# A change to a kernel

A Trainium2 kernel in raw Bass. Each change is traced through the code before it is run; then its result is given, and at the end why.

## The inputs

From the reference program:

~~~python
D_MODEL = 1024
BATCH = 1
SEQ = 1024
DEPTH = 1
DEC_BATCH = 8
DEC_SEQ = 4
PAST_LEN = 1024
PAGE_SIZE = 128
MLA_HEADS = 8
MLA_NOPE = 64
MLA_ROPE = 32
MLA_V = 64
MLA_Q_LORA = 256
MLA_KV_LORA = 128
MLA_SCALE = (MLA_NOPE + MLA_ROPE) ** -0.5
Q_BLOCK = 128
RET_HEADS = 4
RET_DK = 128
RET_DV = 128
RET_CHUNK = 128
N_EXPERTS = 64
N_GROUPS = 8
TOPK_GROUPS = 4
TOP_K = 6
EXPERT_FF = 256
SHARED_FF = 256
ROUTED_SCALE = 2.5
MOE_BLOCK = 128
ROPE_BASE = 10000.0
LN_EPS = 1e-5
RMS_EPS = 1e-6
DEEPNORM_ALPHA = (2 * DEPTH) ** 0.25
DEEPNORM_BETA = (8 * DEPTH) ** -0.25
IN_SPLITS = (MLA_Q_LORA, MLA_KV_LORA, MLA_ROPE, RET_HEADS * RET_DK, RET_HEADS * RET_DK,
             RET_HEADS * RET_DV, RET_HEADS * RET_DV, D_MODEL, D_MODEL)
IN_WIDTH = sum(IN_SPLITS)
kernel_name = 'hybrid_mla_retention_moe_deepnorm_step'
~~~

The reference program's inputs, by name, type and shape:

~~~text
x_prompt: float32 [1, 1024, 1024]
x_sample: float32 [8, 4, 1024]
cache_ckv: float32 [80, 128, 128]
cache_krope: float32 [80, 128, 32]
state_ret: float32 [8, 4, 128, 128]
page_table: int32 [8, 8]
w_in: float32 [1024, 4512]
q_norm_g: float32 [256]
w_q_up: float32 [256, 768]
kv_norm_g: float32 [128]
w_uk: float32 [128, 512]
w_uv: float32 [128, 512]
ret_gn_g: float32 [512]
w_mla_o: float32 [512, 1024]
w_ret_o: float32 [512, 1024]
w_out: float32 [1024, 1024]
ln1_g: float32 [1024]
ln1_b: float32 [1024]
w_router: float32 [1024, 64]
router_bias: float32 [64]
w_exp_gate: float32 [64, 1024, 256]
w_exp_up: float32 [64, 1024, 256]
w_exp_down: float32 [64, 256, 1024]
w_sh_gate: float32 [1024, 256]
w_sh_up: float32 [1024, 256]
w_sh_down: float32 [256, 1024]
ln2_g: float32 [1024]
ln2_b: float32 [1024]
~~~

## The kernel

This version passes the check below. Parts that the changes do not touch are left out, as marked.

~~~python
from contextlib import ExitStack
import concourse.bass as bass
from concourse import mybir
ALU = mybir.AluOpType
ACT = mybir.ActivationFunctionType
F32 = mybir.dt.float32
F32R = mybir.dt.float32r
I32 = mybir.dt.int32
BF16 = mybir.dt.bfloat16
U32 = mybir.dt.uint32
AX = mybir.AxisListType
P = 128
D = 1024
KD = D // P
NT = 9
TOK = NT * P
# ... lines 17 to 20 left out
XT = 1056
TC = XT // 3
QL, KVL, ROPE, NOPE, VD, HEADS = 256, 128, 32, 64, 64, 8
HALF = ROPE // 2
S = 1024
# ... lines 26 to 28 left out
NE, TOPK, FF = 64, 6, 256
# ... lines 30 to 44 left out
def project(nc, passed, banks, x_hi, x_lo, gw_sb, gw_in, gates, rot, rot_in, a_rot, ident, id_in, a_ident, xT, w_in, w_gate, proj):
    with ExitStack() as ctx:
# ... lines 47 to 133 left out
        def _(pe):
# ... lines 135 to 157 left out
            for c in range(2):
                for k in range(KD):
                    for i, (w, x) in enumerate(((gw_hi, x_hi), (gw_hi, x_lo), (gw_lo, x_hi))):
                        mm = nc.tensor.matmul(gate_ps[c][:, 0:TC], w[:, 0, k, :], x[:, k, c * TC:(c + 1) * TC], start=k == 0 and i == 0, stop=k == KD - 1 and i == 2)
# ... lines 162 to 242 left out
                    elif j == 9:
                        evac_short(act, s_.copy, 1, short_act, r)
                    elif j == 13 and not last:
                        round_weights(0, r * 16 + 32)
                    elif j in (5, 7) and last:
                        n = (j - 5) // 2
                        act.wait_ge(gw_in[n], 16)
                        s_.copy(gw_hi[:, n], gw_sb[:, n]).then_inc(gw_rounded, 1)
                evac(act, s_.copy, 1, free_by_act, act_out, r, between)
            with act.Fori(0, NCHUNK // 2 - 1) as r:
                body(r)
            body(NCHUNK // 2 - 1, last=True)
            s_.activation(warm[:], warm[:], ACT.Sigmoid).then_inc(warmed, 1)
def attention(nc, passed, banks, cq_at, mixT, oT, pages, early, ident, ckv, krp, nxt, a, proj, retT, gateT):
    with ExitStack() as ctx:
        sb = lambda n, s, d=F32: ctx.enter_context(nc.sbuf_tensor("t_" + n, s, d))
        sem = lambda n: nc.alloc_semaphore("t_" + n)
        GS = DB // 2
        qg = sb("qg", [P, 2])
        ckvT = sb("ckvT", [P, XT])
        wuv = sb("wuv", [P, HEADS * VD])
        qT = sb("qT", [P, HEADS, XT])
        kT = sb("kT", [P, HEADS, S])
        sums = sb("sums", [P, HEADS, 8])
        rinv = sb("rinv", [P, HEADS, 8])
        rb = sb("rb", [P, 4, 2, VD])
        krs = sb("krs", [ROPE, NS])
        qlat = sb("qlat", [P, DB, HEADS, DQ])
        qrs = sb("qrs", [ROPE, DB, HEADS, DQ])
        bd = sb("bd", [P, 2, P])
        mask = sb("mask", [P, P])
        smask = sb("smask", [P, 2, NS])
        nmax = sb("nmax", [P, 2, 2])
        rec = sb("rec", [P, 512])
        prob = sb("prob", [P, 2, S + NS])
        st_s = sb("st_s", [P, 2, 8])
        s_new = sb("s_new", [P, NS])
        olat_n = sb("olat_n", [P, KVL])
        olat = sb("olat", [P, HEADS, DB, DQ])
        ptab = sb("ptab", [1, DB * 8], I32)
        turned = sb("turned", [P, 16, 512])
        turned_flat = turned[:].rearrange("p a b -> p (a b)")
        cq = nc.alloc_sbuf_tensor_at("t_cq", [P, NT, QL], F32, offset=cq_at)
        rt = turned_flat[:, NT * (QL + KVL):NT * (QL + KVL) + 4 * TC].rearrange("p (a s c) -> p a s c", a=2, s=2)
        pTs = early[:, 0:8 * P].rearrange("p (j n) -> p j n", n=P)
        pTs_new = early[0:NS, 9 * P:10 * P]
        page_both = pages[:, 0:8192].rearrange("p (s j c) -> p s j c", s=GS, j=8)
        page_kvT, page_kv = page_both[:, :, :, 0:P], page_both[:, :, :, P:2 * P]
        page_krT = pages[:, 8192:9216]
        cqT = pages[:, 0:2 * XT].rearrange("p (k t) -> p k t", k=2)
        cos4 = pages[:, 2112:2112 + XT]
        sin4 = pages[:, 3168:3168 + XT]
        w_q = pages[:, 4224:6272].rearrange("p (k b n) -> p k b n", k=2, b=8)
        w_uk = pages[:, 6272:6784]
        wukT = pages[0:NOPE, 6784:7808].rearrange("p (h n) -> p h n", h=HEADS)
# ... lines 298 to 308 stand in the diff
        pv = proj.rearrange("(t p) n -> p t n", p=P)
        PARTS = ((0, 512), (512, 512), (S, NS))
        CONSTS = 3
        short = lambda p: [((2 * p, 2 * p + 1), i) for i in range(4)]
        long = lambda p: [((2 * p + r,), i) for i in range(4, 8) for r in range(2)]
        ITEMS = short(0) + long(0) + short(1) + long(1)[0:2] + [("s", 0)] + long(1)[2:] + short(2) + long(2) + short(3) + long(3)[0:2] + [("s", 1)] + long(3)[2:]
        S_FREE = (2, 6)
        M = len(ITEMS)
        is_s = lambda m: ITEMS[m][0] == "s"
        at_s = [ITEMS.index(("s", g)) for g in range(2)]
        ends_half = lambda m: not is_s(m) and ITEMS[m][0][-1] % 2 == 1 and ITEMS[m][1] in (3, 7)
        half_of = lambda m: (ITEMS[m][0][0] // 2, ITEMS[m][1] // 4)
        n_groups = lambda m: 3 if is_s(m) else 2
        first = [sum(n_groups(j) + ends_half(j) for j in range(m)) for m in range(M + 1)]
        after = lambda m: first[m] + n_groups(m)
        ends = [m for m in range(M) if ends_half(m)]
        by_act = [g != 1 for m in range(M) for g in range(n_groups(m) + ends_half(m))]
        acts = lambda n: sum(by_act[:n])
        dves = lambda n: n - acts(n)
        tiles_to = lambda m: sum(1 for j in range(m) if not is_s(j))
        def bank(j):
            return pS[:, j, :] if j < 4 else pT[:, j - 4, :] if j < 6 else pO[:, j - 6, :]
        def blocks(m, g):
            if is_s(m):
                return [(4 * g + j, P) for j in range(4)] if g < 2 else [(8, NS)]
            if ITEMS[m][1] < 4:
                return [(4 * g + j, P) for j in range(ITEMS[m][1] + 1)]
            return [(4 * g + j, P) for j in range(min(4, ITEMS[m][1] + 1 - 4 * g))]
        def turned_at(m, g):
            n = len(blocks(m, g))
            if is_s(m):
                return pTs[:, 4 * g:4 * g + 4, :] if g < 2 else pTs_new
            i = ITEMS[m][1]
            q0 = (i % 4) * P
            base = 0 if i < 4 else 8 * (ITEMS[m][0][0] % 2)
            return turned[:, base + 4 * g:base + 4 * g + n, q0:q0 + P]
        def turned_from(m, g):
            n, b = len(blocks(m, g)), (first[m] + g) % 2
            if is_s(m) and g == 2:
                return pT[0:NS, b, 0:P]
            return pT[:, b, 0:n * P].rearrange("p (b n) -> p b n", n=P)
        @block.sync
        def _(sp):
            sp.dma_start(w_uk, a["w_uk"]).then_inc(w_uk_in, 16)
            sp.dma_start(wuv[:], a["w_uv"]).then_inc(w_kv_in, 16)
            sp.dma_start(qg[:], a["q_norm_gT"]).then_inc(const_in, 16)
            sp.dma_start(w_q.rearrange("p k b n -> p (k b n)"), a["w_q_ext"]).then_inc(w_in_s, 16)
            sp.dma_start(cos4, a["rope_q"][0]).then_inc(w_in_s, 16)
            sp.dma_start(sin4, a["rope_q"][1]).then_inc(w_in_s, 16)
            sp.dma_start(wukT, a["w_ukT_h"].rearrange("h p n -> p h n")).then_inc(w_in_s, 16)
            sp.dma_start(mask[:], a["causal"]).then_inc(const_in, 16)
            sp.dma_start(smask[:], a["causal_s"]).then_inc(const_in, 16)
            sp.dma_start(ptab[:], a["page_table"].rearrange("(o b) j -> o (b j)", o=1)).then_inc(ptab_in, 16)
            sp.wait_ge(ptab_in, 16)
            def page_of(g, s, j):
                n = (g * GS + s) * 8 + j
                return bass.ds(sp.value_load(ptab[0:1, n:n + 1], min_val=0, max_val=N_PHYS - 1), 1)
            def load_rope(one, s, j):
                sp.dma_start(page_krT[ROPE * s:ROPE * (s + 1), j * P:(j + 1) * P], a["cache_kropeT"][one].rearrange("a p c -> p (a c)")).then_inc(kvT_in, 16)
            for s in range(GS):
                for j in range(8):
                    load_rope(page_of(0, s, j), s, j)
            def load_pages(g):
                for s in range(GS):
                    for j in range(8):
                        n = (g * GS + s) * 8 + j
                        one = page_of(g, s, j)
                        if n == 0:
                            sp.wait_ge(r_mul, 12)
                            sp.sem_inc(passed, 1)
                            sp.wait_ge(n_ok, 24)
                            sp.sem_inc(passed, 1)
                            sp.wait_ge(ql_mm, 1)
                            sp.sem_inc(passed, 1)
                        if g and s == 0 and j == 0:
                            sp.wait_ge(s_done, at_s[0] + 1)
                            sp.sem_inc(passed, 1)
                            sp.wait_ge(sv_done, 1)
                            sp.sem_inc(passed, 1)
# ... lines 388 to 393 stand in the diff
            sp.wait_ge(s_done, at_s[1] + 1)
            sp.wait_ge(sv_done, 2)
            for j in range(2):
                sp.dma_start(w_raw[:, j], a["w_mix"][j]).then_inc(w_in[j], 16)
            for k in range(4):
                sp.dma_start(r_raw[:, k], retT[k * P:(k + 1) * P, :]).then_inc(r_in, 16)
            for s in range(2):
                sp.dma_start(sg[:, s], gateT[D * s:D * s + P, :]).then_inc(sg_in, 16)
        @block.gpsimd
        def _(pool):
            g = nc.gpsimd
            g.memset(bd[:], 0.0).then_inc(bd_clear, 1)
            pool.wait_ge(bd_clear, 1)
            pool.wait_ge(krT_ok, 2)
            g.tensor_copy(kT[64:96, 1:HEADS, :], kT[64:96, 0:1, :].broadcast_to([32, HEADS - 1, S])).then_inc(kr_spread, 1)
            pool.wait_ge(kr_spread, 1)
            pool.wait_ge(bd_clear, 1)
            pool.wait_ge(qrs_ok, 1)
            for b in range(DB):
                s = b % GS
                if b:
                    pool.wait_ge(bd_ok, b)
                g.tensor_copy(bd[ROPE * s:ROPE * (s + 1), b // GS, 32 * s:32 * s + 32], qrs[:, b].rearrange("p h q -> p (h q)")).then_inc(bd_ok, 1)
            pool.wait_ge(bd_ok, DB)
            for n, m in enumerate(ends):
                p, c = half_of(m)
                if n:
                    pool.wait_ge(pt_done, after(ends[n - 1]) + 1)
                pool.wait_ge(rinv_ok, n + 1)
                g.tensor_copy(rb[:], rinv[:, 2 * p:2 * p + 2, 4 * c:4 * c + 4].rearrange("p r j -> p j r").unsqueeze(3).broadcast_to([P, 4, 2, VD])).then_inc(rb_ok, 1)
        @block.vector
        def _(dve):
            v = nc.vector
            for u in range(8):
                p, c = u // 2, u % 2
                dve.wait_ge(k_mm, u + 1)
                v.tensor_copy(kT[0:64, 2 * p + 1, c * 512:(c + 1) * 512], bank(u % 8)[64:P]).then_inc(k_dve, 1)
            for t in range(1, 8, 2):
                dve.wait_ge(v_mm, t + 1)
                v.tensor_copy(v_all[:, t, :], bank(t % 8)).then_inc(v_dve, 1)
            def turned_parts(x):
                c, r = x // 2, x % 2
                at = slice(c * TC, (c + 1) * TC)
                dve.wait_ge(r_ok, 4 * max(x - 1, 0))
                if x == 0:
                    dve.wait_ge(w_in_s, 64)
                for s, tab in enumerate((cos4, sin4)):
                    dve.wait_ge(r_mm, 2 * x + s + 1)
                    v.tensor_tensor(rt[:, x % 2, s], bank(4 + 2 * r + s)[:, 0:TC], tab[:, at], ALU.mult).then_inc(r_mul, 1)
            def turned_sum(x):
                c, r = x // 2, x % 2
                at = slice(c * TC, (c + 1) * TC)
                dve.wait_ge(r_mul, 2 * x + 2)
# ... lines 447 to 459 stand in the diff
            def slot(m, n):
                return pS[:, 2 * (m % 2):2 * (m % 2) + 2, :].rearrange("p a b -> p (a b)")[:, 0:n]
            def softmax_max(m):
                dve.wait_ge(s_done, m + 1)
                if is_s(m):
                    g = ITEMS[m][1]
                    col = lambda i: st_s[:, g, i:i + 1]
                    v.tensor_tensor(s_new[:], pO[:, 1, 256:256 + NS], smask[:, g, :], ALU.add).then_inc(smax, 1)
                    v.tensor_reduce(col(0), slot(m, S), AX.X, ALU.max, negate=True).then_inc(smax, 1)
                    dve.wait_ge(smax, 4 * g + 2)
                    v.tensor_reduce(col(1), s_new[:], AX.X, ALU.max, negate=True).then_inc(smax, 1)
                    dve.wait_ge(smax, 4 * g + 3)
                    v.tensor_tensor(col(2), col(0), col(1), ALU.min).then_inc(smax, 1)
                    dve.wait_ge(smax, 4 * g + 4)
                    dve.sem_inc(max_done, 1)
                    return
                heads, i = ITEMS[m]
                h = len(heads)
                s = slot(m, S).rearrange("p (h n) -> p h n", h=h)
                own = s[:, :, i * P:(i + 1) * P]
                v.tensor_tensor(own, own, mask[:].unsqueeze(1).broadcast_to([P, h, P]), ALU.add).then_inc(masked, 1)
                dve.wait_ge(masked, tiles_to(m) + 1)
                dve.wait_ge(exp_done, max(m - 1, 0))
                v.tensor_reduce(nmax[:, m % 2, 0:h], s[:, :, 0:(i + 1) * P], AX.X, ALU.max, negate=True).then_inc(max_done, 1)
            def evac_dve(m):
                for g in range(n_groups(m)):
                    if not by_act[first[m] + g]:
                        dve.wait_ge(pt_done, first[m] + g + 1)
                        v.tensor_copy(turned_at(m, g), turned_from(m, g)).then_inc(pt_dve, 1)
            def inverted(m):
                p, c = half_of(m)
                dve.wait_ge(exp_done, m + 1)
                v.reciprocal(rinv[:, 2 * p:2 * p + 2, 4 * c:4 * c + 4], sums[:, 2 * p:2 * p + 2, 4 * c:4 * c + 4]).then_inc(rinv_ok, 1)
            def normalise(m):
                p, c = half_of(m)
                dve.wait_ge(o_done, ends.index(m) + 1)
                dve.wait_ge(pt_act, acts(after(m) + 1))
                v.tensor_tensor(oT[:, p, 512 * c:512 * (c + 1)], pO[:, c, :], rec[:], ALU.mult).then_inc(o_ok, 1)
            def sample_sums(g):
                col = lambda i: st_s[:, g, i:i + 1]
                dve.wait_ge(exp_done, at_s[g] + 1)
                v.tensor_tensor(col(5), col(3), col(4), ALU.add).then_inc(ssum, 1)
                dve.wait_ge(ssum, 2 * g + 1)
                v.reciprocal(col(6), col(5)).then_inc(ssum, 1)
            def sample_out(g):
                dve.wait_ge(sv_done, g + 1)
                dve.wait_ge(ssum, 2 * g + 2)
                v.tensor_scalar(olat_n[:], pO[:, 1, 0:KVL], st_s[:, g, 6:7], None, ALU.mult).then_inc(on_ok, 1)
# ... lines 508 to 521 stand in the diff
                if m >= 2 and ends_half(m - 2):
                    normalise(m - 2)
                for g in range(2):
                    if m == at_s[g]:
                        sample_sums(g)
                    if m == at_s[g] + 2:
                        sample_out(g)
            normalise(M - 1)
            dve.wait_ge(os_done, 1)
            for r in range(2):
                v.tensor_copy(oT[VD * r:VD * (r + 1), :, S:XT], pO[0:64, 0, 0:HEADS * NS].rearrange("p (k r n) -> p k r n", r=2, n=NS)[:, :, r, :]).then_inc(os_ok, 1)
        @block.scalar
        def _(act):
            s_ = nc.scalar
            for g, (lo, w) in enumerate(PARTS):
                s_.copy(ckvT[:, lo:lo + w], bank(2 + g)[:, 0:w]).then_inc(ckvT_ok, 1)
            for g, (lo, w) in enumerate(PARTS):
                dst = kT[64:96, 0, lo:lo + w] if g < 2 else krs[:]
                s_.copy(dst, bank(5 + g)[64:96, 0:w]).then_inc(krT_ok, 1)
            for u in range(8):
                p, c = u // 2, u % 2
                act.wait_ge(k_mm, u + 1)
                s_.copy(kT[0:64, 2 * p, c * 512:(c + 1) * 512], bank(u % 8)[0:64]).then_inc(k_act, 1)
            for t in range(0, 8, 2):
                act.wait_ge(v_mm, t + 1)
                s_.copy(v_all[:, t, :], bank(t % 8)).then_inc(v_act, 1)
            act.wait_ge(const_in, 16 * CONSTS)
            for u in range(6):
                arr, (lo, w) = u // 3, PARTS[u % 3]
                act.wait_ge(cq_T, u + 1)
                s_.activation(cqT[:, arr, lo:lo + w], bank(u % 8)[:, 0:w], ACT.Copy, scale=qg[:, arr:arr + 1]).then_inc(cqT_ok, 1)
            for c in range(3):
                at = slice(c * TC, (c + 1) * TC)
                for p in range(4):
                    act.wait_ge(n_mm, 4 * c + p + 1)
                    for r in range(2):
                        s_.activation(qT[0:64, 2 * p + r, at], bank(p)[64 * r:64 * r + 64, 0:TC], ACT.Copy, scale=SCALE).then_inc(n_ok, 1)
            def slot(m, n):
                return pS[:, 2 * (m % 2):2 * (m % 2) + 2, :].rearrange("p a b -> p (a b)")[:, 0:n]
            def expo(m):
# ... lines 562 to 599 left out
        def _(pe):
# ... lines 601 to 610 left out
            for u in range(8):
# ... lines 612 to 616 left out
                t_.matmul(bank(u % 8), w_uk[:, p * P:(p + 1) * P], ckvT[:, c * 512:(c + 1) * 512], start=True, stop=True).then_inc(k_mm, 1)
            pe.wait_ge(w_kv_in, 16)
            for t in range(8):
                pe.wait_ge(k_act, t + 1)
                pe.wait_ge(k_dve, t + 1)
                t_.matmul(bank(t % 8), ckvT[:, t * P:(t + 1) * P], wuv[:], start=True, stop=True).then_inc(v_mm, 1)
            for u in range(6):
                pe.wait_ge(v_act, (u + 2) // 2)
                pe.wait_ge(v_dve, (u + 1) // 2)
                turn(24 + u, lambda t: cq[:, t, (u // 3) * P:(u // 3 + 1) * P], P, u % 3, cq_T)
            pe.wait_ge(v_act, 4)
            pe.wait_ge(v_dve, 4)
            pe.wait_ge(cqT_ok, 6)
            pe.wait_ge(w_in_s, 64)
            for c in range(3):
                at = slice(c * TC, (c + 1) * TC)
                for x in range(8):
                    if c:
                        if x < 4:
                            pe.wait_ge(n_ok, 8 * (c - 1) + 2 * x + 2)
                        else:
                            pe.wait_ge(r_mul, 4 * (c - 1) + x - 3)
                    for k in range(2):
                        mm = t_.matmul(bank(x)[:, 0:TC], w_q[:, k, x, :], cqT[:, k, at], start=k == 0, stop=k == 1)
                    mm.then_inc(n_mm if x < 4 else r_mm, 1)
            pe.wait_ge(r_ok, 8)
            pe.wait_ge(kr_spread, 1)
            def latent_queries():
                pe.wait_ge(n_ok, 24)
                pe.wait_ge(r_mul, 12)
                for h in range(HEADS):
                    mm = t_.matmul(bank(7)[:, h * NS:(h + 1) * NS], wukT[:, h, :], qT[0:64, h, S:XT], start=True, stop=True)
                mm.then_inc(ql_mm, 1)
            def scores(m):
                if m >= 2:
                    pe.wait_ge(exp_done, m - 1)
                s = 2 * (m % 2)
                if is_s(m):
                    g = ITEMS[m][1]
                    pe.wait_ge(kvT_in, 16 * 2 * 32 * (g + 1))
                    pe.wait_ge(bd_ok, DB)
                    for k in range(2):
                        keys = slice(k * 512, (k + 1) * 512)
                        for b in range(GS):
                            t_.matmul(pS[32 * b:32 * b + 32, s + k, :], qlat[:, GS * g + b].rearrange("p h q -> p (h q)"), page_kvT[:, b, 4 * k:4 * k + 4, :], start=True, stop=False)
                        t_.matmul(pS[:, s + k, :], bd[:, g, :], page_krT[:, keys], start=False, stop=True)
                    pe.wait_ge(o_ok, S_FREE[g])
                    new = pO[:, 1, 256:256 + NS]
                    t_.matmul(new, qlat[:, GS * g:GS * (g + 1)].rearrange("p b h q -> p (b h q)"), ckvT[:, S:XT], start=True, stop=False)
# ... lines 666 to 672 stand in the diff
                        mm = t_.matmul(pS[:, s + r + c // 512, 0:w], qT[0:96, h, i * P:(i + 1) * P], kT[0:96, h, c:c + w], start=True, stop=True)
                mm.then_inc(s_done, 1)
            def turned_free(gi):
                if gi >= 2:
                    if by_act[gi - 2]:
                        pe.wait_ge(pt_act, acts(gi - 1))
                    else:
                        pe.wait_ge(pt_dve, dves(gi - 1))
            def turns(m):
                pe.wait_ge(exp_done, m + 1)
                for g in range(n_groups(m)):
                    gi = first[m] + g
                    turned_free(gi)
                    for j, (b, n) in enumerate(blocks(m, g)):
                        mm = t_.transpose(pT[0:n, gi % 2, j * P:(j + 1) * P], prob[:, m % 2, b * P:b * P + n], ident[:])
                    mm.then_inc(pt_done, 1)
            def evacuated(m):
                pe.wait_ge(pt_act, acts(after(m)))
                pe.wait_ge(pt_dve, dves(after(m)))
            def values(m):
                p, c = half_of(m)
                evacuated(m)
                if p:
                    pe.wait_ge(o_ok, 2 * p - 1 + c)
                elif c == 1:
                    pe.wait_ge(ql_ok, 1)
                if c == 1 and p % 2 == 1:
                    pe.wait_ge(ot_ok, (p + 1) // 2)
                last = 4 * c + 3
                for b in range(last + 1):
                    q0 = max(b - 4 * c, 0) * P
                    for r in range(2):
                        h = 2 * p + r
                        mm = t_.matmul(pO[VD * r:VD * (r + 1), c, q0:512], v_all[:, b, h * VD:(h + 1) * VD], turned[:, (4 + 4 * c) * r + b, q0:512], start=b == 0, stop=b == last)
                mm.then_inc(o_done, 1)
            def spread(m):
                gi = after(m)
                turned_free(gi)
                pe.wait_ge(rb_ok, ends.index(m) + 1)
                for j in range(4):
                    mm = t_.transpose(pT[:, gi % 2, j * P:(j + 1) * P], rb[:, j].rearrange("p r d -> p (r d)"), ident[:])
                mm.then_inc(pt_done, 1)
            def sample_values(g):
                evacuated(at_s[g])
                pe.wait_ge(smax, 4 * g + 1)
                for j in range(9):
                    for b in range(GS):
                        out = pO[32 * b:32 * b + 32, 1, 0:KVL]
# ... lines 721 to 728 left out
            pe.wait_ge(n_ok, 20)
            scores(0)
            pe.wait_ge(n_ok, 24)
# ... lines 732 to 753 left out
def retention(nc, passed, banks, x_hi, x_lo, gw_sb, gw_in, first, rot, rot_in, ident, id_in, ckv, krp, a, proj, retT, gateT, out_ret_p, out_ret_s, out_ckv_p, out_ckv_s, out_kr_p, out_kr_s):
    with ExitStack() as ctx:
# ... lines 756 to 764 left out
        lat_g = sb("lat_g", [P, KVL])
# ... lines 766 to 781 left out
        qT = sb("qT", [P, TOK])
# ... lines 783 to 795 left out
        on = sb("on", [P, NT, P])
# ... lines 797 to 811 left out
        R0 = QL + KVL + ROPE
# ... lines 813 to 816 left out
        def _(sp):
# ... lines 818 to 843 left out
            for h in range(HR):
                for i in range(2, CH):
# ... lines 846 to 849 left out
                    if h == 0 and i == 3:
                        sp.dma_start(gng[:], a["ret_gn_gT"]).then_inc(gng_in, 16)
                        sp.dma_start(ckv, pv[:, :, QL:QL + KVL]).then_inc(lat_in, 16)
                        sp.dma_start(lat_kr[:], pv[:, :, QL + KVL:R0]).then_inc(lat_in, 16)
                        sp.dma_start(lat_rot[:].rearrange("p s t c -> p (s t c)"), a["rope16"]).then_inc(lat_in, 16)
                        sp.dma_start(lat_g[:], a["kv_norm_g"].partition_broadcast(P)).then_inc(lat_in, 16)
                    if i == 3 and h == HR - 1:
                        sp.wait_ge(q_rot, 6 * HR)
                        sp.wait_ge(k_rot, 6 * HR)
                        sp.dma_start(cq, pv[:, :, 0:QL]).then_inc(cq_in, 16)
# ... lines 860 to 923 left out
        def _(dve):
# ... lines 925 to 946 left out
            def swish(h):
                for c in range(3):
                    at = slice(c * TC, (c + 1) * TC)
                    dve.wait_ge(sig_ok, 3 * h + c + 1)
                    u = UNITS * h + c
                    v.tensor_tensor(srg[:, h % 2, at], srg[:, h % 2, at], ps[6 + u % 2][:, 0:TC], ALU.mult).then_inc(srg_ok, 1)
# ... lines 953 to 961 left out
            def latents_key():
# ... lines 963 to 970 left out
                v.tensor_scalar(lat_s[:, 0, :], lat_s[:, 0, :], 1.0 / KVL, RMS_EPS, ALU.mult, ALU.add).then_inc(lat_var, 1)
# ... lines 972 to 980 left out
            def latents_norm():
                dve.wait_ge(lat_rstd, 1)
                v.tensor_tensor(ckv, ckv, lat_s[:, 1, :].unsqueeze(2).broadcast_to([P, NT, KVL]), ALU.mult).then_inc(lat_dv, 1)
                dve.wait_ge(lat_dv, 7)
                v.tensor_tensor(ckv, ckv, lat_g[:].unsqueeze(1).broadcast_to([P, NT, KVL]), ALU.mult).then_inc(ckv_ok, 1)
                dve.wait_ge(kr_ok, 2)
            for h in range(HR):
# ... lines 988 to 1000 left out
                v.tensor_tensor(qd[:], qT[:], qdec[:], ALU.mult).then_inc(qd_ok, 1)
# ... lines 1002 to 1004 left out
                v.tensor_tensor(qd_own, qT[:, S:S + NS].rearrange("p (b q) -> p b q", b=DB), qdec[:, S:S + NS].rearrange("p (b q) -> p b q", b=DB), ALU.mult).then_inc(qs_ok, 1)
# ... lines 1006 to 1055 left out
            v.tensor_scalar(cq_s[:, 0, :], cq_s[:, 0, :], 1.0 / QL, RMS_EPS, ALU.mult, ALU.add).then_inc(cq_var, 1)
            gained(HR - 1)
            dve.wait_ge(cq_rstd, 1)
            v.tensor_tensor(cq, cq, cq_s[:, 1, :].unsqueeze(2).broadcast_to([P, NT, QL]), ALU.mult).then_inc(cq_dv, 1)
            dve.wait_ge(cq_dv, 3)
        @block.scalar
        def _(act):
# ... lines 1063 to 1068 left out
            def unit(h, u):
                i, c = u // 3, u % 3
                at = slice(c * TC, (c + 1) * TC)
                bank = ps[6 + (UNITS * h + u) % 2][:, 0:TC]
# ... lines 1073 to 1085 left out
            for h in range(HR):
# ... lines 1087 to 1092 left out
                for g in range(6):
                    dst, part = (qT, kT)[g // 3], g % 3
# ... lines 1095 to 1123 left out
        def _(pe):
# ... lines 1125 to 1131 left out
            def gates(h, lo, hi):
                for j in range(lo, hi):
# ... lines 1134 to 1139 left out
                    for k in range(KD):
                        for s, (w, x) in enumerate(((gw_hi, x_hi), (gw_hi, x_lo), (gw_lo, x_hi))):
                            mm = t_.matmul(ps[6 + u % 2][:, 0:TC], w[:, n % 2, k, :], x[:, k, c * TC:(c + 1) * TC],
# ... lines 1143 to 1151 left out
            for h in range(HR):
# ... lines 1153 to 1186 left out
                for g in range(2):
                    for c in range(4):
                        at = slice((4 * g + c) * P, (4 * g + c + 1) * P)
                        mm = t_.matmul(ps[2 + g][:, c * P:(c + 1) * P], kT[:, at], qT[:, at], start=True, stop=True)
                    mm.then_inc(att_mm, 1)
                t_.matmul(ps[4][0:NS, 0:NS], kT[:, S:S + NS], qT[:, S:S + NS], start=True, stop=True).then_inc(att_mm, 1)
# ... lines 1193 to 1247 left out
def mixing(nc, passed, mixT, oT, pages, nxt, wo, wo1_in, a, gateT, tok_list):
    with ExitStack() as ctx:
# ... lines 1250 to 1261 left out
        t1 = pages[:, 5632 + 2 * XT:5632 + 2 * XT + 2 * TC].rearrange("p (u n) -> p u n", u=2)
        t2 = pages[:, 4224:4224 + 2 * TC].rearrange("p (u n) -> p u n", u=2)
# ... lines 1264 to 1323 left out
        def _(dve):
# ... lines 1325 to 1332 left out
            def first_product(j, c):
                u = 3 * j + c
                at = slice(c * TC, (c + 1) * TC)
# ... lines 1336 to 1339 left out
                v.tensor_tensor(t1[:, u % 2], sg[j % 2][:, 0, at], A[u % 3][:, 0:TC], ALU.mult).then_inc(ta_ok, 1)
            def second_product(j, c):
                u = 3 * j + c
                at = slice(c * TC, (c + 1) * TC)
                dve.wait_ge(b_done, u + 1)
                v.tensor_tensor(t2[:, u % 2], sg[j % 2][:, 1, at], B[u % 3][:, 0:TC], ALU.mult).then_inc(tb_ok, 1)
# ... lines 1346 to 1378 left out
        def _(pe):
            t_ = nc.tensor
            def part(out, w0, hi, lo, j, c):
                at = slice(c * TC, (c + 1) * TC)
                for k in range(4):
                    for s, (w, x) in enumerate(((w_hi, hi), (w_hi, lo), (w_lo, hi))):
                        mm = t_.matmul(out[:, 0:TC], w[:, j % 2, w0 + k, :], x[:, k, at], start=k == 0 and s == 0, stop=k == 3 and s == 2)
# ... lines 1386 to 1403 left out
            for c in range(3):
                for k in range(4):
                    mm = t_.matmul(A[c][:, 0:TC], w_raw[:, 0, k, :], oT[:, k, c * TC:(c + 1) * TC], start=k == 0, stop=k == 3)
                mm.then_inc(a_done, 1)
            pe.wait_ge(w_lo_ok, 1)
            for k in range(4):
                pe.wait_ge(r_lo_ok, k + 1)
                for c in range(3):
                    at = slice(c * TC, (c + 1) * TC)
                    for s, (w, x) in enumerate(((w_hi, rT_hi), (w_hi, rT_lo), (w_lo, rT_hi))):
                        mm = t_.matmul(B[c][:, 0:TC], w[:, 0, 4 + k, :], x[:, k, at], start=k == 0 and s == 0, stop=k == 3 and s == 2)
# ... lines 1415 to 1421 left out
            for k in range(4):
                t_.matmul(A[0][:, 0:TC], w_hi[:, 1, k, :], oT_hi[:, k, 0:TC], start=k == 0, stop=k == 3)
def trunk(nc, passed, begun, parts, mixT, ident, early, wo_parts, m_parts, wb, gu_in, ready, pages, wo1_in, w_d, d_in, ln2_in, a, h_rows, tok_list, meta):
    with ExitStack() as ctx:
# ... lines 1426 to 1436 left out
        sgg = pages[:, 8256:8256 + 2 * TC].rearrange("p (k n) -> p k n", k=2)
# ... lines 1438 to 1481 left out
        (w_in_s, c_in, x_in, pl, wo1_hi_ok, wo1_lo_ok, m_hi_ok, m_lo_ok, y_done, z_ok, st, var_ok, rstd_ok,
         scaled, h_ok, h_out, turned, hT_ok, r_done, sc_ok, rt, rt_alone, rk_done, tot_done, slot_ok, gu_done, sgg_ok, a1_ok, act_ok,
         bk, meta_out, built, l_done, y_raw, up_done) = [sem(n) for n in (
            "w_in c_in x_in pl wo1_hi_ok wo1_lo_ok m_hi_ok m_lo_ok y_done z_ok st var_ok rstd_ok "
            "scaled h_ok h_out turned hT_ok r_done sc_ok rt rt_alone rk_done tot_done slot_ok gu_done sgg_ok a1_ok act_ok "
# ... lines 1487 to 1565 left out
        def _(act):
# ... lines 1567 to 1583 left out
            def gate(c):
                act.wait_ge(gu_done, c + 1)
                act.wait_ge(act_ok, c)
                s_.activation(sgg, gate_banks[c][:, :, 0:TC], ACT.Sigmoid).then_inc(sgg_ok, 1)
# ... lines 1588 to 1625 left out
        def _(dve):
# ... lines 1627 to 1654 left out
            def choose(b):
                n = [b * (CHOOSE + PLACE)]
                def link(ins):
                    n[0] += 1
                    ins.then_inc(rt, 1)
                    dve.wait_ge(rt, n[0])
# ... lines 1661 to 1706 left out
            def place(b):
                n = [b * (CHOOSE + PLACE) + CHOOSE]
                def link(ins):
                    n[0] += 1
                    ins.then_inc(rt, 1)
                    dve.wait_ge(rt, n[0])
                T0 = G * b
                link(v.tensor_reduce(wsum[:, 0, :], w6[:], AX.X, ALU.add))
                link(v.reciprocal(wsum[:, 1, :], wsum[:, 0, :]))
                link(v.scalar_tensor_tensor(w_tok[:, T0:T0 + G, :], w6[:], ROUTED_SCALE, wsum[:, 1, :].unsqueeze(2).broadcast_to([P, G, TOPK]), ALU.mult, ALU.mult))
                dve.wait_ge(rk_done, b + 1)
                for t in range(G):
                    at = slice(t * TOPK, (t + 1) * TOPK)
                    ins = v.tensor_tensor(prod[:, at, :], oh[:, at, :], K[:, t * NE:(t + 1) * NE].unsqueeze(1).broadcast_to([P, TOPK, NE]), ALU.mult)
                link(ins)
                link(v.tensor_reduce(r6[:].rearrange("p t k -> p (t k)"), prod[:], AX.X, ALU.add))
                link(v.scalar_tensor_tensor(slot[:].rearrange("p t k -> p (t k)"), f6[:], float(TOK), r6[:].rearrange("p t k -> p (t k)"), ALU.mult, ALU.add))
                if b == NT // G - 1:
                    last, ranks_last = slot[:, G - 1, :], r6[:, G - 1, :]
                    v.scalar_tensor_tensor(last.unsqueeze(1), last.unsqueeze(1), valid[:, NT - 1:NT], dump[:, NT - 1, :].unsqueeze(1), ALU.mult, ALU.add).then_inc(rt_alone, 1)
                    v.tensor_scalar(ranks_last, ranks_last, valid[:, NT - 1:NT], beyond[:, 0:1], ALU.mult, ALU.add).then_inc(rt_alone, 1)
                    dve.wait_ge(rt_alone, 2)
                link(v.tensor_copy(slot_c[:, T0:T0 + G, :], slot[:]))
                dve.sem_inc(slot_ok, 1)
                assert n[0] == (b + 1) * (CHOOSE + PLACE), n
            def build(b):
                T0 = G * b
                if b == 0:
                    dve.wait_ge(y_done, NT)
                else:
                    dve.wait_ge(l_done, b)
                v.tensor_tensor(ranked[:], iota[:].unsqueeze(1).broadcast_to([P, G * TOPK, P]),
                                r6[:].rearrange("p t k -> p (t k)").unsqueeze(2).broadcast_to([P, G * TOPK, P]), ALU.is_equal).then_inc(built, 1)
                for d in range(2):
                    v.tensor_tensor(placed[:, :, d, :], oh[:], place_l[:, d, T0 * TOPK:(T0 + G) * TOPK].unsqueeze(2).broadcast_to([P, G * TOPK, NE]), ALU.mult).then_inc(built, 1)
            def swished(c):
                dve.wait_ge(sgg_ok, c + 1)
                v.tensor_tensor(sgg, sgg, gate_banks[c][:, :, 0:TC], ALU.mult).then_inc(a1_ok, 1)
            def gated(c):
                dve.wait_ge(a1_ok, c + 1)
                dve.wait_ge(up_done, c + 1)
                v.tensor_tensor(aT[:, :, c * TC:(c + 1) * TC], sgg, up_banks[c][:, :, 0:TC], ALU.mult).then_inc(act_ok, 1)
# ... lines 1749 to 1772 left out
                s, c = 1, 0
                while s <= NE:
                    link(v.tensor_copy(pre[:, 1 - c, 0:s], pre[:, c, 0:s]))
                    link(v.tensor_tensor(pre[:, 1 - c, s:], pre[:, c, s:], pre[:, c, 0:NE + 1 - s], ALU.add))
                    s, c = 2 * s, 1 - c
                start = pre[:, c, :]
                link(v.tensor_scalar(eqk[:], start[:, 1:], pid[:, 0:1], None, ALU.is_le))
                link(v.tensor_reduce(bt[:, 0:1], eqk[:], AX.X, ALU.add))
                other = pre[:, 1 - c, :]
                link(v.tensor_scalar(other, iota[:, 0:NE + 1], bt[:, 0:1], None, ALU.is_equal))
                link(v.tensor_tensor(other, other, start, ALU.mult))
                link(v.tensor_reduce(bt[:, 1:2], other, AX.X, ALU.add))
                link(v.tensor_tensor(bt[:, 2:3], pid[:], bt[:, 1:2], ALU.subtract))
                link(v.tensor_scalar(bt[:, 3:4], bt[:, 0:1], float(TOK), None, ALU.mult))
                link(v.scalar_tensor_tensor(bt[:, 4:5], bt[:, 2:3], float(P), bt[:, 3:4], ALU.mult, ALU.add))
                link(v.tensor_scalar(bt[:, 5:6], bt[:, 0:1], NE - 1.0, None, ALU.min))
                link(v.tensor_scalar(bt[:, 4:5], bt[:, 4:5], float(P), float(LIST - P), ALU.add, ALU.min))
                link(v.tensor_copy(meta_i[:, 0:1], bt[:, 5:6]))
                link(v.tensor_copy(meta_i[:, 1:2], bt[:, 4:5]))
                link(v.tensor_scalar(bt[:, 6:7], start[:, NE:], 1.0, 3.0, ALU.max, ALU.add))
                link(v.tensor_copy(nblk_i[:], bt[:, 6:7]))
                link(v.tensor_scalar(nblk_i[:], nblk_i[:], 2, None, ALU.logical_shift_right))
                assert n[0] == BK_STEPS, n
            residue(0)
            residue(1)
            for n in range(KD):
                k = (n + 4) % KD
                dve.wait_ge(wo1_hi_ok, n + 1)
                v.tensor_tensor(wo1_lo[:, k], w_gu[:, k], wo1_hi[:, k].bitcast(F32), ALU.subtract).then_inc(wo1_lo_ok, 1)
            dve.wait_ge(c_in, 16 * NCONST)
            dve.wait_ge(pl, 3)
            residue(2)
            for t in range(NT):
                statistics(t)
                normalised(t)
                if 3 <= t + 2 < NT - 1:
                    residue(t + 2)
                if t == 5:
                    choose(0)
                if t == 7:
# ... lines 1813 to 1822 stand in the diff
            place(2)
            build(2)
            counted()
            swished(2)
            first_lists()
            overflow()
            gated(2)
            for j in range(4):
                dve.wait_ge(w_hi_ok, j + 1)
                at_k = slice(2 * j, 2 * j + 2)
                v.tensor_tensor(w_lo[2][:, :, at_k, :], wb[2][:, :, at_k, :], half_hi[:, :, at_k, :].bitcast(F32), ALU.subtract).then_inc(w_lo_ok, 1)
        @block.tensor
        def _(pe):
            t_ = nc.tensor
            RAW = 4
            def out_raw():
                pe.wait_ge(wo1_in, 16)
                for k in range(RAW):
                    mm = t_.matmul(Y[0][:, 1, :], mixT[:, k, tok(0)], w_gu[:, k, :], start=k == 0, stop=False)
                mm.then_inc(y_raw, 1)
            def out(t, c):
                n = n_of(t)
                if c == 0:
                    pe.wait_ge(m_lo_ok, t + 1)
                    if t >= 2:
                        pe.wait_ge(z_ok, t - 1)
                hi, lo = ((wo_hi, wo_lo), (wo1_hi, wo1_lo))[c]
                for k in range(RAW if c and t == 0 else 0, KD):
                    if c and t < 2:
                        pe.wait_ge(wo1_lo_ok, (k - RAW) % KD + 1)
                    for s, (m, w) in enumerate(((m_hi, hi), (m_hi, lo), (m_lo, hi))):
                        mm = t_.matmul(Y[t % 2][0:n, c, :], m[:, t % 2, k, 0:n], w[:, k, :], start=k == 0 and s == 0, stop=k == KD - 1 and s == 2)
                if c:
                    mm.then_inc(y_done, 1)
            def out_short():
                pe.wait_ge(z_ok, NT - 2)
                for k in range(KD):
                    for s, w in enumerate(((wo_hi, wo1_hi), (wo_lo, wo1_lo))):
                        for g in range(4):
                            mm = t_.matmul(Y[0][32 * g:32 * g + NS, 0, 0:256], mixT[:, k, tok(NT - 1)], w[g // 2][:, k, (g % 2) * 256:(g % 2 + 1) * 256].bitcast(F32),
# ... lines 1863 to 1882 left out
            def ranks(b):
                pe.wait_ge(rt, b * (CHOOSE + PLACE) + 20)
# ... lines 1885 to 1890 left out
            def unit(bank, c, i, b=None):
                for k in range(KD):
# ... lines 1893 to 1895 left out
                    mm = t_.matmul(bank[:, i % 2, 0:TC], w_gu[:, k, i * P:(i + 1) * P], hT[:, k, c * TC:(c + 1) * TC], start=k == 0, stop=k == KD - 1)
# ... lines 1897 to 2269 left out
        S = GX + [ctx.enter_context(nc.psum_tensor(f"c_S{i}", [P, 2, 512], F32)) for i in range(2)]
# ... lines 2271 to 2396 left out
def program(nc, a, o):
# ... lines 2398 to 2406 left out
    with nc.semaphore("passed") as passed, ExitStack() as whole:
# ... lines 2408 to 2415 left out
        ckv = early[:, 0:NT * KVL].rearrange("p (t c) -> p t c", t=NT)
        krp = early[:, NT * KVL:NT * (KVL + NOPE + ROPE)].rearrange("p (t c) -> p t c", t=NT)
# ... lines 2418 to 2481 left out
def host_arrays(i):
# ... lines 2483 to 2493 left out
    wq = i["w_q_up"].reshape(QL, HEADS, NOPE + ROPE)
    x1, x2 = wq[:, :, NOPE:NOPE + HALF], wq[:, :, NOPE + HALF:]
    straight, swapped = [np.concatenate(two, axis=2).reshape(QL, 2, P) for two in ((x1, x2), (x2, x1))]
    wq = np.concatenate([wq[:, :, 0:NOPE].reshape(QL, 4, P), np.stack([straight, swapped], axis=2).reshape(QL, 4, P)], axis=1)
# ... lines 2498 to 2516 left out
    place = 8 * (np.arange(NT)[None, :, None] * P + np.arange(P)[:, None, None]) + np.arange(TOPK)[None, None, :]
# ... lines 2518 to 2522 left out
    h = {
# ... lines 2524 to 2537 left out
        "place_l": np.stack([-((NOWHERE - place) // P * P), -((NOWHERE - place) % P)], axis=1).reshape(P, -1).astype(f), "entry": np.stack([place, 0 * place], axis=3).reshape(P, -1).astype(f),
# ... lines 2539 to 2547 left out
        "w_ukT_h": i["w_uk"].reshape(KVL, HEADS, NOPE).transpose(1, 2, 0),
# ... lines 2549 to 2553 left out
RETURNED = {"y_p": (1, S, D), "y_s": (DB, DQ, D), "ckv_p": (1, S, KVL), "kr_p": (1, S, ROPE), "ret_p": (1, 4, 128, 128),
            "ckv_s": (DB, DQ, KVL), "kr_s": (DB, DQ, ROPE), "ret_s": (DB, 4, 128, 128)}
# ... lines 2556 to 2566 left out
~~~

## The check

Each version is built for the chip and then run in the instruction-level simulator with its race detector on. The run must end, and the outputs must be finite and agree with the reference within bounds. A version can fail by a data race, a semaphore race, a deadlock, NaN or inf, wrong values, a read of memory that it has not written, or a refusal by the build. The simulator fills memory that was never written with NaN and refuses most reads of bytes that still belong to an earlier tile.

## Change 1, to the kernel above

~~~diff
--- before.py
+++ after.py
@@ -298,11 +298,11 @@
         v_all = mixT[:, 0:4, :].rearrange("p k t -> p (k t)")[:, 0:8 * HEADS * VD].rearrange("p (t n) -> p t n", t=8)
         pS, pT, pO = banks[:, 0:4, :], banks[:, 4:6, :], banks[:, 6:8, :]
         (const_in, ptab_in, w_kv_in, w_uk_in, w_in_s, ckvT_ok, krT_ok, kr_spread,
-         k_mm, k_act, k_dve, v_mm, v_act, v_dve, cq_T, cqT_ok, n_mm, n_ok, r_mm, r_mul, r_ok, ql_mm, ql_ok, qrs_ok, bd_ok, bd_clear, rinv_ok, rb_ok,
+         k_mm, k_act, k_dve, v_mm, v_act, v_dve, cq_T, cqT_ok, n_mm, n_ok, r_mm, r_mul, r_ok, r_sum, r_moved, ql_mm, ql_ok, qrs_ok, bd_ok, bd_clear, rinv_ok, rb_ok,
          s_done, masked, max_done, exp_done, pt_done, pt_act, pt_dve, o_done, o_ok, smax, ssum, sv_done, on_ok, ot_done, ot_ok,
          os_done, os_ok, kvT_in) = [sem(n) for n in (
             "const_in ptab_in w_kv_in w_uk_in w_in ckvT_ok krT_ok kr_spread "
-            "k_mm k_act k_dve v_mm v_act v_dve cq_T cqT_ok n_mm n_ok r_mm r_mul r_ok ql_mm ql_ok qrs_ok bd_ok bd_clear rinv_ok rb_ok "
+            "k_mm k_act k_dve v_mm v_act v_dve cq_T cqT_ok n_mm n_ok r_mm r_mul r_ok r_sum r_moved ql_mm ql_ok qrs_ok bd_ok bd_clear rinv_ok rb_ok "
             "s_done masked max_done exp_done pt_done pt_act pt_dve o_done o_ok smax ssum sv_done on_ok ot_done ot_ok "
             "os_done os_ok kvT_in").split()]
         block = ctx.enter_context(nc.Block())
@@ -388,6 +388,10 @@
                         sp.dma_start(page_both[:, s, j, :], a["cache_both"][one].rearrange("a p c -> p (a c)")).then_inc(kvT_in, 16)
                         if g:
                             load_rope(one, s, j)
+            for x in (4, 5):
+                sp.wait_ge(r_sum, x - 3)
+                for j in range(4):
+                    sp.dma_start(qT[64:96, 4 * (x % 2) + j, 2 * TC:3 * TC], rt[32 * j:32 * j + 32, x % 2, 0]).then_inc(r_moved, 16)
             load_pages(0)
             load_pages(1)
             r_raw, w_raw, sg, r_in, w_in, sg_in = nxt
@@ -447,13 +451,17 @@
                 for j in range(4):
                     part = slice(32 * j, 32 * j + 32)
                     v.tensor_tensor(qT[64:96, 4 * r + j, at], rt[part, x % 2, 0], rt[part, x % 2, 1], ALU.add).then_inc(r_ok, 1)
+            def turned_whole(x):
+                dve.wait_ge(r_mul, 2 * x + 2)
+                v.tensor_tensor(rt[:, x % 2, 0], rt[:, x % 2, 0], rt[:, x % 2, 1], ALU.add).then_inc(r_sum, 1)
             for x in range(4):
                 turned_parts(x)
                 turned_sum(x)
-            turned_parts(4)
-            turned_parts(5)
+            for x in (4, 5):
+                turned_parts(x)
+                turned_whole(x)
             def sample_queries():
-                dve.wait_ge(r_ok, 24)
+                dve.wait_ge(r_moved, 16 * 8)
                 v.tensor_copy(qrs[:], qT[64:96, :, S:XT].rearrange("p h (b q) -> p b h q", b=DB)).then_inc(qrs_ok, 1)
                 dve.wait_ge(ql_mm, 1)
                 v.tensor_copy(qlat[:], bank(7)[:, 0:HEADS * NS].rearrange("p (h b q) -> p b h q", h=HEADS, b=DB)).then_inc(ql_ok, 1)
@@ -508,14 +516,11 @@
             dve.wait_ge(const_in, 16 * CONSTS)
             softmax_max(0)
             softmax_max(1)
-            turned_sum(4)
             for m in range(M):
                 if m + 2 < M:
                     softmax_max(m + 2)
                 evac_dve(m)
-                if m == 0:
-                    turned_sum(5)
-                if m == 1:
+                if m == 3:
                     sample_queries()
                 if ends_half(m):
                     inverted(m)
@@ -666,7 +671,10 @@
                     t_.matmul(new, qrs[:, GS * g:GS * (g + 1)].rearrange("p b h q -> p (b h q)"), krs[:], start=False, stop=True).then_inc(s_done, 1)
                     return
                 heads, i = ITEMS[m]
-                pe.wait_ge(r_ok, 8 * (((i + 1) * P - 1) // TC + 1))
+                chunk = ((i + 1) * P - 1) // TC
+                pe.wait_ge(r_ok, 8 * min(chunk + 1, 2))
+                if chunk == 2:
+                    pe.wait_ge(r_moved, 16 * 8)
                 for r, h in enumerate(heads):
                     for c in range(0, (i + 1) * P, 512):
                         w = min(512, (i + 1) * P - c)
@@ -1813,10 +1821,10 @@
                     place(0)
             build(0)
             choose(1)
+            place(1)
+            build(1)
             swished(0)
             gated(0)
-            place(1)
-            build(1)
             choose(2)
             swished(1)
             gated(1)
~~~

### Trace

1. The diff, hunk by hunk:
 - Semaphores `r_sum` and `r_moved` are added to both the tuple and the name string.
 - SP gains eight DMAs before `load_pages(0)`, from `rt[32*j.., x%2, 0]` to `qT[64:96, 4*(x%2)+j, 704:1056]`, each raising `r_moved` by 16.
 - DVE gains `turned_whole(x)`, an in-place add in `rt[:, x%2, 0]` that raises `r_sum`; x = 4, 5 now use it. `sample_queries` waits for `r_moved` 128.
 - In DVE's code, `turned_sum(4)` ahead of the item loop and `turned_sum(5)` in it go, and `sample_queries` moves from m == 1 to m == 3.
 - PE `scores` waits for `r_ok` up to 16, and for `r_moved` 128 when the chunk is 2.
 - In `trunk`, `place(1)` and `build(1)` move ahead of `swished(0)` and `gated(0)`.

2. Names. Both lists insert `r_sum r_moved` after `r_ok`, so the unpacking order matches. This closes.

3. Counts. `r_ok` now comes only from `turned_sum(0..3)`, four each, for a total of 16. The printed waits on it are `4 * max(x - 1, 0)` (12 at x = 4, 16 at x = 5), the PE's 8, and `8 * min(chunk + 1, 2)`, at most 16. `r_mul` still reaches 12: two per x over six x. `r_sum` reaches 2, and SP waits for 1 at x = 4 and 2 at x = 5. `r_moved` reaches 2 × 4 × 16 = 128. Only the full total is waited for, so the Trainium skill's warning in "DMA: Bandwidth & Descriptors" about intermediate counts of a shared DMA semaphore does not bite. No printed wait is out of reach.

4. Is the in-place add ordered with the products? `turned_parts(4)` writes `rt[:, 0, 0]` and `rt[:, 0, 1]` after `r_ok` 12, which means the sums of x = 0, 1, 2 are done, x = 2 being the last reader of slot 0. `turned_whole(4)` waits for `r_mul` 10, which covers both products of x = 4. `turned_parts(5)` writes slot 1 after `r_ok` 16, so x = 3 has finished reading it. `turned_whole(5)` waits for `r_mul` 12. All four operands sit in SBUF on the same partitions, so the add is legal. This closes.

5. Does each DMA see finished data and write the right rows? SP waits for `r_sum` 1 before reading slot 0 and 2 before slot 1. Old `turned_sum` put `rt[32j..]` into head `4*r + j` with r = x % 2, columns `at` = 704..1056 for c = 2. The DMA destination names the same heads, rows and columns: 32 rows by 352 floats on each side. Values agree.

6. Are readers of `qT[64:96, :, 704:1056]` held? For i = 4, the columns are 512..640 and 639 // 352 = 1, so the new columns are not touched. For i = 5, 767 // 352 = 2, so the PE waits for `r_moved` 128. The copy into `qrs` also waits for 128. This closes.

7. Who reuses the source bytes of those DMAs? `rt` is `turned_flat[:, NT*(QL+KVL) : ... + 4*TC]`, starting at 9 × 384 = 3456 and ending at 3456 + 1408 = 4864. Its parts are: a=0,s=0 at 3456..3808; a=0,s=1 at 3808..4160; a=1,s=0 at 4160..4512; a=1,s=1 at 4512..4864. It aliases `turned`, whose rows are 512 long, so rows 6 to 9 overlap it.

8. When does `turned` first write there? `short(0)` gives m = 0..3 with i = m. `turned_at` has base 0, rows `4*g` to `4*g + i`, and columns `i*128` to `i*128 + 128`.
 - m = 0, g = 1: row 4, flat 2048..2176. Clear.
 - m = 2, g = 1: rows 4..6; row 6 takes 3072 + 256 = 3328..3456. It ends exactly where `rt` begins.
 - m = 3, g = 1: rows 4..7, columns 384..512; row 6 takes 3456..3584 and row 7 takes 3968..4096.
 So m = 3 overwrites columns 0..128 of `rt[:, 0, 0]` on all 128 partitions. Those are source bytes of the four x = 4 DMAs.

9. Which engine makes that write? `by_act` is `g != 1`, so g = 1 belongs to DVE: `evac_dve(3)`, `v.tensor_copy(turned_at(m, g), turned_from(m, g))`. Before the change, the last reader of `rt` slot 0 was `turned_sum(4)`, a DVE instruction ahead of the loop with its own `r_ok`. The reader is now a DMA.

10. Does anything order the DMA's reads before `evac_dve(3)`? On DVE, the only wait on `r_moved` is in `sample_queries`. In the m = 3 trip, the code runs `softmax_max(5)`, then `evac_dve(3)`, and only then `if m == 3: sample_queries()`. So that wait stands after the write. `evac_dve(3)` itself waits only for `pt_done`.

11. Could the order arrive through the PE? `pt_done` for m = 3 comes from `turns(3)`, which waits for `exp_done` 4 and `turned_free`. The scores for m = 3 have 511 // 352 = 1. Items m = 4 and 5 have i = 4 and also chunk 1. The first wait on `r_moved` in `scores` is m = 6. The PE's main loop (lines 732 to 753) is left out. The printed pieces point to a lookahead of two: `scores(m)` waits for `exp_done` m - 1, there are two `pS` slots, and DVE runs `softmax_max(m + 2)`. With that lookahead, `scores(5)` precedes `turns(3)` and `scores(6)` does not.

12. Could it arrive through ACT or SP? `r_moved` is a new name, and its waits are confined to the two printed places, so no unchanged ACT line can wait on it. SP issues the DMAs and passes on to `load_pages(0)` without waiting for their completion, and page loads gate only the later "s" items. Issue on SP's queue does not mean that the reads have finished. A read of `rt[:, 0, 0, 0:128]` by DMA and a write by DVE therefore remain unordered.

13. Deadlock in the attention part: SP's new waits need only DVE's pre-loop work. `sample_queries` at m = 3 needs `r_moved` and `ql_mm`, whose printed waits do not lead back to it. `ql_ok` is first needed by `values` with c == 1, at the end of `long(0)`. No cycle appears.

14. `trunk`: `place(1)` waits for `rk_done` 2 and `build(1)` for `l_done` 1. The PE's placement of ranks and lists against the gate units is left out, so a cycle there can be neither shown nor excluded. It would come after attention in any case.

15. Weighing: semaphore totals, destinations and values all hold. The fault is that SP's x = 4 DMAs read `rt` while `evac_dve(3)` may overwrite the same `turned` bytes, with the one DVE wait placed just after that write. It is a missing order rather than a matter of timing, and attention comes before the unseen trunk question. The forecast is a data race reported in SBUF.

Verdict before the run: it fails with a data race (chance of passing: 10 in 100).

### Result

The version failed with a data race.

~~~text
RaceCondition: Single-core race (core 0)
WRITE(t_turned) without proper synchronization with prior op READ(t_turned) that updates t_r_moved to 16, but this WRITE only waited on t_r_moved >= 0 since its last clear or decrement (4 increments before that are not counted). The prior op is SDMA packets on HWDGE queue of SP (qSPDynamicHW) engines 0,1,2,3,4,5,6,7,8,9,10,11,12,13,14,15 (#139 on engine 0).
Prior Instruction I-4450 :  SP DMACopy wait:S[t_r_sum]>=1 out=[dt.float32@t_qT_set+541376:[[8448, 32], [1, 352]]] in=[dt.float32@t_turned_set+3456:[[8192, 32], [1, 352]]] queue=qSPDynamicHW mode=Copy oob_is_err=True cce_op=AluOpType.bypass single_packet=False ant_dge_precooked=False  update:S[t_r_moved]+=16
Current Instruction I-5702 : DVE TensorCopy wait:S[t_pt_done]>=8 out=[dt.float32@t_turned_set+2432:[[8192, 128], [512, 4], [1, 128]]] in=[dt.float32@banks_set+2560:[[4096, 128], [1, 512]]]  update:S[t_pt_dve]++1
~~~

## Trying a fix

Steps 8 to 10 found this: I-4450 reads `rt` at 3456 and I-5702, waiting only for `pt_done` 8, is `evac_dve(3)` with g = 1. DVE must hold `r_moved` 128 before that copy; waiting there alone leaves `sample_queries` and its `ql_mm` wait where they are.

~~~diff
--- before.py
+++ after.py
@@ -520,4 +520,6 @@
                 if m + 2 < M:
                     softmax_max(m + 2)
+                if m == 3:
+                    dve.wait_ge(r_moved, 16 * 8)
                 evac_dve(m)
                 if m == 3:
~~~

At 128 all eight reads are over. ACT's later write over slot 1, at m = 5, follows too: `turned_free(9)` waits for `evac_dve(3)` through `pt_dve` 4. SP's moves need only `r_sum` and the page table, so no cycle forms in attention. The main risk is `place(1)` and `build(1)` ahead of `gated(0)` in `trunk`, where the left-out PE order could still deadlock; that keeps the forecast short of certain. Chance of passing: 76 in 100.

The patched version passed the check.

The run confirms that a wait for `r_moved` 128 before `evac_dve(3)` closes the race and that no deadlock follows, in attention or in `trunk`; the patched version was not run on a chip. The patch cures the fault. It gives up only the overlap of the moves with that one copy, since `sample_queries` waits for the same count in that trip. Calling `sample_queries` before `evac_dve(m)` would also order them, with its `ql_mm` wait earlier.

## Why change 1 failed

The deciding rule is on the Trainium skill's page "DMA: Bandwidth & Descriptors": the order available against a DMA is its full completion count. In the passing kernel the last readers of `rt` were DVE's own `turned_sum(4)` and `turned_sum(5)`, and `sample_queries` waited for `r_ok` 24 at m = 1, before the write. A chip running the failing version could send overwritten query values; how often is not known.

The trace in hindsight. The forecast was right, by the reported cause. Steps 8 to 10 decided it, and they hold. Step 11 leaned on the left-out PE loop for "a lookahead of two"; the message confirms that no order arrived by that path. Step 4 miscounts the add, which has two inputs and one output, not four operands; its conclusion holds. For later overwrites the trace followed slot 0 alone: ACT's copy at m = 5 reaches the x = 5 source at 4160 to 4224, and in the patched version `turned_free(9)` orders it after `evac_dve(3)`. Step 14's open doubt over `place(1)` and `build(1)` is settled for the check, since the patched version keeps that reorder and passes. Step 13's absence of a cycle is borne out likewise.

To carry over. When a compute reader of aliased scratch is replaced by a DMA, find the first later write to those bytes on each engine and check that the write is ordered after a wait for the DMA's full count. That wait may stand on the writing engine or reach it through another engine's semaphore, but a wait that follows the write in the same loop trip does not order it.
